# A change to a kernel

A Trainium2 kernel in Tile for eight cores. Each change is traced through the code before it is run; then its result is given, and at the end why.

## The inputs

From the reference program:

~~~python
D_MODEL = 2048
BATCH = 1
SEQ = 256
DEPTH = 1
CHUNK = 64
Q_BLOCK = 128
SB_HEAD_DIM = 128
SB_WIDTH = D_MODEL // 4
SB_HEADS = SB_WIDTH // SB_HEAD_DIM
FOX_HEAD_DIM = 128
FOX_WIDTH = D_MODEL // 4
FOX_HEADS = FOX_WIDTH // FOX_HEAD_DIM
RWKV_HEAD_DIM = 64
RWKV_WIDTH = D_MODEL // 2
RWKV_HEADS = RWKV_WIDTH // RWKV_HEAD_DIM
DECAY_LORA = 64
AAA_LORA = 64
GATE_LORA = 160
RWKV_IN = 3 * RWKV_WIDTH + DECAY_LORA + AAA_LORA + GATE_LORA
N_BRANCHES = 3
N_IN = 3 * SB_WIDTH + 3 * FOX_WIDTH + FOX_HEADS + RWKV_IN + N_BRANCHES * D_MODEL
D_FF = 4 * D_MODEL
RMS_EPS = 1e-6
RWKV_GN_EPS = 64e-5
kernel_name = 'hybrid_sb_fox_rwkv7_block'
_drawn_inputs = setup_float32
def setup_float32(seed: int = 0) -> dict:
    key = jax.random.key(0)
    ks = jax.random.split(key, 24)
    L, D = DEPTH, D_MODEL
    def nrm(k, shape, scale):
        return jax.random.normal(k, shape, jnp.float32) * scale
    return {
        'x': nrm(ks[0], (BATCH, SEQ, D), 1.0),
        'norm_mix_pre': 1.0 + nrm(ks[1], (L, D), 0.05),
        'norm_mix_post': 1.0 + nrm(ks[2], (L, D), 0.05),
        'norm_mlp_pre': 1.0 + nrm(ks[3], (L, D), 0.05),
        'norm_mlp_post': 1.0 + nrm(ks[4], (L, D), 0.05),
        'w_in': nrm(ks[5], (L, D, N_IN), D ** -0.5),
        'b_forget': 1.0 + nrm(ks[6], (L, FOX_HEADS), 0.5),
        'rwkv_mu': jax.random.uniform(ks[7], (L, RWKV_IN), jnp.float32),
        'rwkv_w0': nrm(ks[8], (L, RWKV_WIDTH), 0.5),
        'rwkv_w_up': nrm(ks[9], (L, DECAY_LORA, RWKV_WIDTH), 0.5 * DECAY_LORA ** -0.5),
        'rwkv_a0': nrm(ks[10], (L, RWKV_WIDTH), 0.1),
        'rwkv_a_up': nrm(ks[11], (L, AAA_LORA, RWKV_WIDTH), 0.5 * AAA_LORA ** -0.5),
        'rwkv_g_up': nrm(ks[12], (L, GATE_LORA, RWKV_WIDTH), GATE_LORA ** -0.5),
        'rwkv_k_k': 0.85 + nrm(ks[13], (L, RWKV_WIDTH), 0.05),
        'rwkv_k_a': 1.0 + nrm(ks[14], (L, RWKV_WIDTH), 0.05),
        'rwkv_r_k': nrm(ks[15], (L, RWKV_HEADS, RWKV_HEAD_DIM), 0.1),
        'rwkv_ln_w': 1.0 + nrm(ks[16], (L, RWKV_WIDTH), 0.05),
        'rwkv_ln_b': nrm(ks[17], (L, RWKV_WIDTH), 0.01),
        'w_branch_a': nrm(ks[18], (L, SB_WIDTH, D), SB_WIDTH ** -0.5),
        'w_branch_b': nrm(ks[19], (L, FOX_WIDTH, D), FOX_WIDTH ** -0.5),
        'w_branch_c': nrm(ks[20], (L, RWKV_WIDTH, D), RWKV_WIDTH ** -0.5),
        'w_out': nrm(ks[21], (L, D, D), D ** -0.5),
        'w_mlp_up': nrm(ks[22], (L, D, D_FF), D ** -0.5),
        'w_mlp_down': nrm(ks[23], (L, D_FF, D), D_FF ** -0.5),
    }
def setup_float32(seed=0):
    import zlib
    import numpy as np
    out = dict(_drawn_inputs(seed))
    spreads = {}
    factors = {'rwkv_k_k': 52.361, 'rwkv_ln_w': 2.799, 'rwkv_ln_b': 25.048}
    for name, (base, spread) in spreads.items():
        noise = np.random.default_rng([zlib.crc32(name.encode()), seed]).standard_normal(out[name].shape)
        drawn = base * np.exp(spread * noise) if base else spread * noise
        out[name] = __import__('jax').numpy.asarray(drawn.astype(out[name].dtype))
    for name, factor in factors.items():
        out[name] = (out[name] * factor).astype(out[name].dtype)
    return out
def setup_inputs():
    return {k: jnp.asarray(v).astype(jnp.bfloat16) for k, v in setup_float32(0).items()}
~~~

## The kernel

This version passes the check below. Parts that the changes do not touch are left out, as marked.

~~~python
import numpy as np
import concourse.bass as bass
from concourse import mybir
BF = mybir.dt.bfloat16
F32 = mybir.dt.float32
AF = mybir.ActivationFunctionType
OP = mybir.AluOpType
GROUPS = [list(range(8))]
D = 2048
EXPS = float(np.exp(-0.5))
LN2 = float(np.log(2.0))
def input_shard_spec():
    c = ("core_a", "core_b", "hbm")
    return {
        "rwkv_w0": (None, c), "rwkv_a0": (None, c), "rwkv_k_k": (None, c), "rwkv_k_a": (None, c),
        "rwkv_ln_w": (None, c), "rwkv_ln_b": (None, c), "rwkv_r_k": (None, c, None),
        "rwkv_w_up": (None, None, c), "rwkv_a_up": (None, None, c), "rwkv_g_up": (None, None, c),
        "w_branch_a": (None, None, c), "w_branch_b": (None, None, c), "w_branch_c": (None, None, c),
        "w_out": (None, c, None), "w_mlp_up": (None, None, c), "w_mlp_down": (None, c, None),
    }
def _constants():
    import ml_dtypes
# ... lines 23 to 41 left out
    m0 = ((j[:, None] // 2 == j[None, :] // 2) & (j[:, None] == j[None, :] + 1)).astype(np.float64)
    bf["gs"] = two(strict - m0.T)
    bf["hs"] = two(strict.T - m0)
    sel8 = np.zeros((128, 128))
# ... lines 46 to 77 left out
def kernel(tc, ins, outs):
    nc = tc.nc
    V, S, G, T = nc.vector, nc.scalar, nc.gpsimd, nc.tensor
# ... lines 81 to 89 left out
    SYNC = mybir.DependencyInfo(mybir.DependencyClass.Sync, mybir.DependencyReason.DATA)
    NOSYNC = mybir.DependencyInfo(mybir.DependencyClass.NoSync, mybir.DependencyReason.DATA)
    def after(inst, prev, info=NOSYNC):
        tc.add_manual_dep(inst.ins, prev.ins.name, info, reason="order")
        return inst
    from contextlib import ExitStack
    with ExitStack() as st:
# ... lines 97 to 102 left out
        def t1(shape, dt, name, tag=None):
            return ap_.tile(shape, dt, name=name, tag=tag or name)
        def psum(pool, shape, dt, tag):
            return pool.tile(shape, dt, name=tag, tag=tag)
        def MM(o=F32, w=512):
            return psum(mm, [128, w], o, "mm")
        def CH(o=F32, w=512):
            return psum(ch, [128, w], o, "ch")
        def AT(o=F32, w=512):
            return psum(at, [128, w], o, "at")
        last = {}
        def lane(name):
            def f(inst):
                if name in last:
                    after(inst, last[name])
                last[name] = inst
                return inst
            return f
        E, W, L, Q = lane("act"), lane("dve"), lane("pool"), lane("pe")
        bulks = []
        def bulk(dst, src, depth=5, gate=None):
            d = nc.sync.dma_start(out=dst, in_=src)
            if gate is not None:
                after(d, gate, SYNC)
            if len(bulks) >= depth:
                after(d, bulks[-depth], SYNC)
            bulks.append(d)
            return d
        def bulks_k(dst, src, n, step, depth=5, gate=None):
            for q in range(0, n, step):
                bulk(dst[:, q:q + step], src[:, q:q + step], depth, gate)
        def small(dst, src):
            return nc.sync.dma_start(out=dst, in_=src)
# ... lines 136 to 153 left out
        PC = {}
# ... lines 155 to 171 left out
        def C(name):
            o, w = off[name]
            return cb[:, o:o + w]
        def CF(name):
            o, w = foff[name]
            return cf[:, o:o + w]
        w_inr = w_in.rearrange("(k p) f -> p k f", p=128)
        wl = wp.tile([128, 2, 164], BF, name="wl")
        w_own = w_in[bass.ds(pid * 256, 256)].rearrange("(k p) f -> p k f", p=128)
        wda = wp.tile([128, 16, 128], BF, name="wda", tag="wbc")
        wra = [wp.tile([128, 2, 16, 128], BF, name="wra%d" % i, tag="wd%d" % i) for i in range(3)]
        wsl = [wra[i // 2][:, i % 2] for i in range(6)]
        WK, WR, WV, WQA, WKA, WVA = wsl
        def ldw(dst, c0):
            bulks_k(dst, w_inr[:, :, bass.ds(c0, 128)], 16, 4)
        bulks_k(wda, w_inr[:, :, 6148:6276], 16, 4)
        wup = wp.tile([128, 128], BF, name="wup")
        gup0 = wp.tile([128, 128], BF, name="gup0")
        gup1 = wp.tile([32, 128], BF, name="gup1")
# ... lines 191 to 197 left out
        wg = [wp.tile([128, 16, 256], BF, name="wg%d" % i, tag="wd3" if i == 0 else "wg%d" % i) for i in range(3)]
        def ldg(i):
            bulks_k(wg[i], w_inr[:, :, bass.ds(pid * 256 + 6436 + 2048 * i, 256)], 16, 4)
# ... lines 201 to 215 left out
        wba = wp.tile([128, 4, 256], BF, name="wba")
        wbb = wp.tile([128, 4, 256], BF, name="wbb")
        wbc = wp.tile([128, 8, 256], BF, name="wbc", tag="wbc")
# ... lines 219 to 224 left out
        wo = wp.tile([128, 2, D], BF, name="wo")
# ... lines 226 to 233 left out
        wu = wp.tile([128, 16, 1024], BF, name="wu")
# ... lines 235 to 249 left out
        pv = t1([128, 32], F32, "pv")
        pp = AT(BF, 1024)
        T.transpose(pp[:, 0:16], prow[:], ident[0:16, 0:16])
        V.tensor_copy(pv[:, 0:16], pp[:, 0:16])
        lastrs = [None]
        def rsq(o, i, eps=0):
            a = S.activation(o, i, AF.Ln, bias=epst[:, eps:eps + 1])
            lastrs[0] = S.activation(o, o, AF.Exp, scale=-0.5)
            return a
# ... lines 259 to 276 left out
        RB = t1([128, 256], F32, "RB")
        def proj(o, w, k0=0, k1=16):
            return [T.matmul(o, w[:, k, 0:128], uT[:, k], start=k == 0, stop=k == 15) for k in range(k0, k1)]
        def proj_iter(o, w):
            for k in range(16):
                yield T.matmul(o, w[:, k, 0:128], uT[:, k], start=k == 0, stop=k == 15)
        def fill(g, n):
            for _ in range(n):
                m_ = next(g, None)
                if m_ is not None:
                    Q(m_)
        def shifted(w, mu_, outt, nm):
# ... lines 289 to 291 left out
            def post(a=True, b=True):
                if a:
                    W(V.tensor_tensor(zr[:, 1:257], ps[:, 0:256], RB[:], OP.mult))
                if not b:
                    return
                tmp = wk.tile([128, 256], BF, name="shtmp", tag="shtmp")
                W(V.tensor_scalar(tmp[:], zr[:, 1:257], OM(mu_), None, OP.mult))
                W(V.scalar_tensor_tensor(outt[:], zr[:, 0:256], P(mu_), tmp[:], OP.mult, OP.add))
# ... lines 300 to 302 left out
        for m_ in proj(pw_, wda, 0, 4):
            Q(m_)
        prb = AT()
        for h in range(2):
            dg = wk.tile([128, 128], F32, name="dg", tag="dg")
# ... lines 308 to 311 left out
        for m_ in proj(pw_, wda, 4, 16):
            Q(m_)
        pp2 = AT(BF, 1024)
        ppt = T.transpose(pp2[:, 0:r], prow2[0:r, :], ident[0:r, 0:r])
        V.tensor_copy(pv[:, 16:16 + r], pp2[:, 0:r])
        om = t1([128, 32], F32, "om")
        V.tensor_scalar(om[:, 16:16 + r], pv[:, 16:16 + r], -1.0, 1.0, OP.mult, OP.add)
        def P(name):
            return pv[:, PC[name]:PC[name] + 1]
        def OM(name):
            return om[:, PC[name]:PC[name] + 1]
# ... lines 323 to 325 left out
        def opened(outs_, n):
            return tc.collective(replica_groups=GROUPS, shared_outs=outs_, sems=n)
        def send(cc, i, dst, src, **kw):
            inc = cc.remote_dma_broadcast_einops(dst, src, remote_sem=cc.sems[i], **kw)
            cc.wait_inc(cc.sems[i], inc, acquire=[dst])
# ... lines 331 to 354 left out
        def hs(h):
            return slice(64 * h, 64 * h + 64)
        uN = [t1([128, 16, 128], BF, "uN%d" % h, "xt%d" % h) for h in range(2)]
        def unorm(i0, i1):
            for i in range(i0, i1):
                h, q = i // 4, i % 4
                L(G.tensor_tensor(uN[h][:, q * 4:q * 4 + 4], uT[:, q * 4:q * 4 + 4, h * 128:h * 128 + 128],
                                  RB[:, h * 128:h * 128 + 128].unsqueeze(1).to_broadcast([128, 4, 128]), OP.mult))
# ... lines 363 to 393 left out
        E(S.activation(gam[:], gd[:], AF.Exp, scale=-EXPS / 2))
        pp3 = AT(BF, 1024)
        Q(T.transpose(pp3[:, 0:3], prow3[:], ident[0:3, 0:3]))
        W(V.tensor_copy(pv[:, 16 + r:18 + r], pp3[:, 0:2]))
        W(V.tensor_scalar(pv[:, 18 + r:19 + r], pp3[:, 2:3], 0.5, None, OP.mult))
        plA = AT()
        for b, (o, c0, m) in enumerate([(plA[:, 0:256], 0, 128), (plA[0:36, 256:512], 128, 36)]):
            for k in range(2):
# ... lines 402 to 436 left out
        def pairs(o, lhs, rhs, start=True, stop=True):
            r_ = []
            for c in range(4):
                for h in range(2):
                    r_.append(Q(T.matmul(o[hs(h), c], lhs[hs(h), c], rhs[hs(h), c], start=start, stop=stop and (start or c == 3))))
            return r_
# ... lines 443 to 450 left out
        pkm = pairs(psK3, kt, ar)
        ptk = AT(BF, 1024)
        ptk4 = ptk[:, 0:768].rearrange("p (s c n) -> p s c n", s=3, c=4)
        def totok(si, src):
            for c in range(4):
                for h in range(2):
                    Q(T.transpose(ptk4[hs(h), si, c], src[hs(h), c, 0:64], ident[hs(h), hs(h)]))
        for i, src in enumerate([ar, kt, bt]):
            totok(i, src)
        NE = wk.tile([128, 4, 64], BF, name="NE", tag="NEa")
        W(V.tensor_tensor(NE[:], psB3[:, :, 0:64], bc4(C("lt0")), OP.mult))
        A = wk.tile([128, 4, 64], BF, name="A", tag="A")
        W(V.tensor_tensor(A[:], psL3, bc4(C("sl")), OP.mult))
        Gs = t1([128, 4, 64], BF, "Gs", "tka")
        W(V.tensor_tensor(Gs[:], psB3[:, :, 0:64], bc4(C("gs")), OP.mult))
        Hs = t1([128, 4, 64], BF, "Hs", "kka")
        W(V.tensor_tensor(Hs[:], psL3, bc4(C("hs")), OP.mult))
        KM = t1([128, 4, 128], BF, "KM")
        BB = t1([128, 4, 128], BF, "BB")
# ... lines 470 to 479 left out
        Y = wk.tile([128, 4, 128], BF, name="Yr", tag="Yr")
# ... lines 481 to 484 left out
        def seed(o, src, start=True):
            for h in range(2):
                Q(T.matmul(o[hs(h)], ident[hs(h), hs(h)], src[hs(h)], start=start, stop=False))
        def elim(lv, NE, A):
            NEn = An = NT = None
            if lv < 5:
# ... lines 491 to 495 left out
                NEn = wk.tile([128, 4, 64], BF, name="NE%d" % lv, tag="NE%d" % (lv % 2))
                W(V.tensor_tensor(NEn[:], pC, bc4(C("lt%d" % (lv + 1))), OP.mult))
            if lv < 4:
# ... lines 499 to 503 left out
                An = wk.tile([128, 4, 64], BF, name="A", tag="A")
                S.activation(An[:], pA, AF.Copy)
                if lv in (1, 3):
                    NT = t1([128, 4, 64], BF, "NT%d" % lv, "av" if lv == 1 else "kk")
                    W(V.tensor_tensor(NT[:], pA, bc4(C("ltt%d" % (lv + 1))), OP.mult))
            return NEn, An, NT
        def merge(NT, NE, lv):
            pM = v3(CH())
            pairs(pM, NT, NE)
            M = t1([128, 4, 64], BF, "M%d" % lv)
            S.activation(M[:], pM, AF.Copy)
            return M
        def elimY(lv, NE, Y):
# ... lines 517 to 522 left out
            if lv < 2:
                Yn = wk.tile([128, 4, 128], BF, name="Yr", tag="Yr")
                S.activation(Yn[:], pY_, AF.Copy)
            else:
                Yn = t1([128, 4, 128], BF, "TAX") if lv == 3 else wk.tile([128, 4, 128], BF, name="Yr", tag="Yr")
# ... lines 528 to 534 left out
        def gate_iter(b, h, bank):
            g3 = bank()[:, 0:256].rearrange("p (m n) -> p m n", m=2)
            yield g3
            for m in range(2):
                for k in range(16):
                    yield T.matmul(g3[:, m], wg[b][:, k, m * 128:m * 128 + 128], uN[h][:, k], start=k == 0, stop=k == 15)
# ... lines 541 to 551 left out
        S.activation(Y[:, :, 64:128], pX, AF.Copy)
        psA = AT()
        Q(T.matmul(psA[0:16, :], C("g16"), lrecv[:], start=True, stop=True))
        lsum = t1([16, 512], BF, "lsum")
# ... lines 556 to 561 left out
        Y = elimY(0, NE, Y)
# ... lines 563 to 569 left out
        Y = elimY(1, NE1, Y)
        fill(gK, 3)
        M45 = merge(NT4, NE5, 4)
        Y = elimY(2, M23, Y)
        fill(gK, 8)
        pf = AT()
        for h in range(2):
            Q(T.matmul(pf[:, h:h + 1], lf[32:36, 1, h * 128:(h + 1) * 128], onef[32:36], start=True, stop=True))
# ... lines 578 to 589 left out
        p00 = next(g00)
        zb = AT()
        z3 = zb[:, 0:384].rearrange("p (b n) -> p b n", b=3)
        skeys = [(0, 0), (0, 1), (1, 1)]
        za = t1([128, 3, 128], F32, "za")
        def scores():
            for b, (kb, qb) in enumerate(skeys):
                Q(T.matmul(z3[:, b], kT[:, kb * 128:kb * 128 + 128], qT[:, qb * 128:qb * 128 + 128], start=True, stop=True))
        TAX = elimY(3, M45, Y)
# ... lines 599 to 610 left out
        ST = [None]
# ... lines 612 to 621 left out
            def post():
                s_ = t1([128, 64], BF, "ST%d" % (c + 1))
                W(V.tensor_scalar(s_[:], pS[:, 0:64], gam[:, c:c + 1], None, OP.mult))
                ST.append(s_)
            return post
        def ymat(c):
            for h in range(2):
                o = pY[hs(h), c * 64:c * 64 + 64]
                Q(T.matmul(o, KM[hs(h), c, 64:128], vtok[hs(h), c], start=True, stop=False))
                Q(T.matmul(o, BB[hs(h), c, 64:128], TAX[hs(h), c, 64:128], start=False, stop=c == 0))
                if c > 0:
                    Q(T.matmul(o, RT[hs(h), c], ST[c][hs(h)], start=False, stop=True))
        va = t1([128, 2, 128], BF, "va")
        pvv = MM()
        def values(h, k0, k1):
            for k in range(k0, k1):
                Q(T.matmul(pvv[:, h * 128:(h + 1) * 128], uT[:, k, h * 128:(h + 1) * 128], WVA[:, k], start=k == 0, stop=k == 15))
# ... lines 639 to 641 left out
        MT = t1([128, 4, 64], BF, "MT")
# ... lines 643 to 645 left out
        RT = t1([128, 4, 64], BF, "RT")
# ... lines 647 to 649 left out
        W(V.scalar_tensor_tensor(zs[:, 2, 1:256], lf[:, 1, 0:255], P("mu_g1"), zs[:, 2, 1:256], OP.mult, OP.add))
        fz = AT()
        f3 = fz[:, 0:384].rearrange("p (b n) -> p b n", b=3)
        pbon = CH()
# ... lines 654 to 683 left out
        values(0, 0, 8)
        bt_ = AT()
        b3 = bt_[:, 0:384].rearrange("p (b n) -> p b n", b=3)
        for b in (2, 0, 1):
# ... lines 688 to 718 left out
        fill(g00, 10)
        pbt = AT(BF, 1024)
        for b in range(3):
            Q(T.transpose(pbt[:, b * 128:b * 128 + 128], pb[:, b], ident))
        def gate_mm(b, h, bank):
            r_ = list(gate_iter(b, h, bank))
            return r_[0], r_[1:]
# ... lines 726 to 742 left out
        W(V.tensor_copy(pT_[:], pbt[:, 0:384].rearrange("p (b n) -> p b n", b=3)))
        py = AT()
        Q(T.matmul(py[:, 0:128], va[:, 0], aT[:, 0], start=True, stop=False))
        Q(T.matmul(py[:, 0:128], va[:, 0], pT_[:, 0], start=False, stop=True))
# ... lines 747 to 776 left out
        def gate_tanh(b, h, g3):
            if gts[h] is None:
                gts[h] = t1([128, 3, 2, 128], F32, "gts%d" % h, "gts")
            E(S.activation(gts[h][:, b], g3, AF.Tanh, scale=0.5))
        def gate_post(b, h, g3):
            gsc = gscs[:, b - 1]
            E(S.activation(gsc, g3, AF.Abs))
            yield
            E(S.activation(gsc, gsc, AF.Exp, scale=-1.0))
            yield
            E(S.activation(gsc, gsc, AF.Ln, bias=1.0))
            yield
            W(V.scalar_tensor_tensor(gsc, g3, 0.0, gsc, OP.min, OP.subtract))
            yield
            E(S.activation(gts[h][:, b], gsc, AF.Exp))
            yield
        E(S.preload_act_table_set(SET0))
        gate_tanh(0, 0, p00)
        gate_tanh(1, 0, p10)
        g3, m20 = gate_mm(2, 0, CH)
        Q(m20[0])
        gate_tanh(2, 0, g3)
        gn = t1([128, 3, 256], BF, "gn")
        xs0 = t1([128, 2], F32, "xs0")
        ev = wp.tile([128, 2, 2, 8, 128], BF, name="ev", tag="wd0")
        eva, evc = ev[:, 0], ev[:, 1]
        recv_ = wp.tile([128, 2, 8, 256], BF, name="recv", tag="wd2")
        recv = [recv_[:, h] for h in range(2)]
        hT = [t1([128, 8, 2, 8, 16], BF, "hT%d" % h) for h in range(2)]
        hTf = [t[:].rearrange("p r c q i -> p r (c q i)") for t in hT]
        blkA = ExitStack()
        ca = blkA.enter_context(opened([eva[:, 0], eva[:, 1], evc[:, 0], evc[:, 1], recv[0], recv[1], hTf[0], hTf[1]], 10))
        for h in range(2):
            send(ca, h, eva[:, h], ya[:, h * 128:h * 128 + 128], repeat="R p f -> S p R f")
            send(ca, 8 + h, evc[:, h], yl[h][:], repeat="R p f -> S p R f")
        def rows_out(*args):
            return list(rows_gen(*args))
        def rows_gen(cc, si, h, lhs, nk, w, dst, name, sc, lanes=False, cuts=(2, 4)):
            part = t1([128, D], BF, name, "part%d" % h)
            lo = 0
            for cb_ in range(4):
                if h and not lanes and cb_ == 3:
                    mms = []
                    for j in range(2):
                        po = (MM, CH)[j]()
                        c0 = 256 * j
                        for k in range(nk):
                            m_ = T.matmul(po[:, 0:256], lhs(k), w(k, cb_)[:, c0:c0 + 256], start=k == 0, stop=k == nk - 1)
                            if mms:
                                after(m_, mms[-1])
                            mms.append(m_)
                        cs_ = slice(1536 + c0, 1792 + c0)
                        if j:
                            S.activation(part[:, cs_], po[:, 0:256], AF.Copy, scale=sc)
                        else:
                            W(V.tensor_scalar(part[:, cs_], po[:, 0:256], sc, None, OP.mult))
                else:
                    po = CH() if lanes and cb_ in ((2, 3), (0, 1, 2, 3))[h] else MM()
                    mms = [T.matmul(po[:], lhs(k), w(k, cb_), start=k == 0, stop=k == nk - 1) for k in range(nk)]
                    cs_ = slice(cb_ * 512, cb_ * 512 + 512)
                    if cb_ % 2 == 0:
                        (W if lanes or h else (lambda i: i))(V.tensor_scalar(part[:, cs_], po[:], sc, None, OP.mult))
                    else:
                        evac[0] = (E if lanes else (lambda i: i))(S.activation(part[:, cs_], po[:], AF.Copy, scale=sc))
                if cb_ + 1 in cuts:
                    hi = cb_ + 1
                    cc_, dst_ = (cc[0], dst[0]) if isinstance(cc, list) else (cc, dst)
                    send(cc_, si + cuts.index(hi), dst_[32 * lo:32 * hi], part[:, 512 * lo:512 * hi],
                         rearrange="R (S i) (q f) -> S (q i) R f", sizes=dict(q=2 * (hi - lo), i=16))
                    lo = hi
                yield mms
        evac = [None]
        def reduce(rcv):
            pr = AT()
            return pr, [T.matmul(pr[:, 0:256], ident, rcv[:, rr], start=rr == 0, stop=rr == 7) for rr in range(8)]
        vrl = []
        def vreduce(rcv, W, h):
            a = t1([128, 2, 256], F32, "vr%d" % h, "part%d" % h)
            W(V.tensor_tensor(a[:], rcv[:, 0:2], rcv[:, 2:4], OP.add))
            for i in range(4, 8, 2):
                W(V.tensor_tensor(a[:], a[:], rcv[:, i:i + 2], OP.add))
            W(V.tensor_tensor(a[:, 0], a[:, 0], a[:, 1], OP.add))
            return a[:, 0]
        mT = [t1([128, 2, 128], BF, "mT%d" % h) for h in range(2)]
        def branch(h):
            p = CH()
            p4 = p[:].rearrange("p (b m n) -> p b m n", b=2, m=2)
            mms = []
            for b, wb in enumerate([wba, wbb]):
                for m in range(2):
                    for k in range(4):
                        mms.append(T.matmul(p4[:, b, m], wb[:, k, m * 128:m * 128 + 128], eva[:, h, 4 * b + k], start=k == 0, stop=k == 3))
            gm = t1([128, 2, 2, 128], F32, "gm", "gm")
            if h:
                W(V.scalar_tensor_tensor(gm[:, 0], gts[h][:, 0], 1.0, p4[:, 0], OP.add, OP.mult))
                W(V.scalar_tensor_tensor(gm[:, 1], gts[h][:, 1], 2.0, p4[:, 1], OP.mult, OP.mult))
            else:
                W(V.scalar_tensor_tensor(gm[:], gts[h][:, 0:2], 1.0, p4, OP.add, OP.mult))
            pc = CH()
            pc2 = pc[:, 0:256].rearrange("p (m n) -> p m n", m=2)
            mms2 = []
            for m in range(2):
                for k in range(8):
                    mms2.append(T.matmul(pc2[:, m], wbc[:, k, m * 128:m * 128 + 128], evc[:, h, k], start=k == 0, stop=k == 7))
            yield mms, mms2
            gc = t1([128, 2, 128], F32, "gc", "bon")
            if h:
                G.tensor_tensor(gm[:, 0], gm[:, 0], gm[:, 1], OP.add)
            else:
                W(V.tensor_tensor(gm[:, 0], gm[:, 0], gm[:, 1], OP.add))
            if h:
                W(V.scalar_tensor_tensor(gc[:], gts[h][:, 2], 2.0, pc2, OP.mult, OP.mult))
            else:
                W(V.scalar_tensor_tensor(gc[:], gts[h][:, 2], 1.0, pc2, OP.add, OP.mult))
            yield
            W(V.tensor_tensor(mT[h][:], gc[:], gm[:, 0], OP.add))
            yield
        x2 = [t1([128, 256], F32, "x2%d" % h, ["x20", "cs"][h]) for h in range(2)]
        hls = []
        def midnorm(h, W, E, mid=lambda: None):
            st = AT()
            g2 = T.matmul(st[:, 3:4], CF("gsum"), xs0[:, h:h + 1], start=True, stop=True)
            pr = vreduce(recv[h], W, h)
            ss = wk.tile([128, 3], F32, name="ss", tag="ss")
            scr = t1([128, 256], F32, "scr", "lb")
            E(S.activation(scr[:], pr, AF.Square, scale=float(D ** -0.5), accum_out=ss[:, 0:1]))
            pm = t1([128, 256], F32, "pm%d" % h, ["pe", "za"][h])
            W(V.tensor_tensor(pm[:], pr, gn[:, 0], OP.mult))
            scr2 = t1([128, 256], F32, "scr2", "sp")
            E(S.activation(scr[:], pm[:], AF.Square, scale=float(D ** -0.5), accum_out=ss[:, 2:3]))
            vrl.append(W(V.scalar_tensor_tensor(scr2[:], pm[:], 2.0 / D, xres[:, h], OP.mult, OP.mult, accum_out=ss[:, 1:2])))
            yield [g2]
            g1 = T.matmul(st[:, 0:3], CF("gsum"), ss[:], start=True, stop=True)
            rs = wk.tile([128, 4], F32, name="rs", tag="rs")
            E(rsq(rs[:, 0:1], st[:, 0:1]))
            last["act"] = lastrs[0]
            mid()
            sc_ = wk.tile([128, 4], F32, name="sc_", tag="sc_")
            W(V.tensor_copy(sc_[:], st[:, 0:4]))
            W(V.scalar_tensor_tensor(rs[:, 1:2], sc_[:, 2:3], rs[:, 0:1], sc_[:, 1:2], OP.mult, OP.add))
            W(V.scalar_tensor_tensor(rs[:, 2:3], rs[:, 1:2], rs[:, 0:1], sc_[:, 3:4], OP.mult, OP.add))
            E(rsq(rs[:, 3:4], rs[:, 2:3]))
            last["act"] = lastrs[0]
            W(V.scalar_tensor_tensor(x2[h][:], pm[:], rs[:, 0:1], xres[:, h], OP.mult, OP.add))
            yield [g1]
            hh = wk.tile([128, 256], BF, name="hh", tag="hh")
            W(V.scalar_tensor_tensor(hh[:], x2[h][:], rs[:, 3:4], gn[:, 1], OP.mult, OP.mult))
            pht = AT(BF, 1024)
            tr = [T.transpose(pht[:, c * 128:c * 128 + 128], hh[:, c * 128:c * 128 + 128], ident) for c in range(2)]
            hl = t1([128, 256], BF, "hl%d" % h)
            hls.append(E(S.activation(hl[:], pht[:, 0:256], AF.Copy)))
            send(ca, 6 + h, hTf[h], hl[:], repeat="R p f -> S p R f")
            yield tr
        def warmup(n, bank=MM):
            pw_ = bank()
            return [T.matmul(pw_[:], ident, cb[:, 0:512], start=True, stop=True) for _ in range(n)]
        def chain(*groups):
            for a, b in zip(groups, groups[1:]):
                after(b[0], a[-1])
        wof = lambda k, c: wo[:, k, c * 512:c * 512 + 512]
        B0 = branch(0)
        b0, b0c = next(B0)
        next(B0)
        next(B0)
        g01, m01 = gate_mm(0, 1, CH)
        pgm3 = []
        def gain(i):
            pgn = AT()
            pgm3.append(T.matmul(pgn[:, 0:256], C("sel8")[0:8], grow[:, i], start=True, stop=True))
            W(V.tensor_copy(gn[:, i], pgn[:, 0:256]))
        for h in range(2):
            scr = t1([128, 256], BF, "scr", "ksq")
            E(S.activation(scr[:], xres[:, h], AF.Square, scale=float(D ** -0.5), accum_out=xs0[:, h:h + 1]))
        gain(0)
        gain(1)
        w0 = rows_out(ca, 2, 0, lambda k: mT[0][:, k], 2, wof, recv[0], "pto0", 0.5, True)
        bulks_k(wu[:, 5:16], wur[:, 5:16], 11, 1, 6, evac[0])
        gain(2)
        gate_tanh(0, 1, g01)
        E(S.preload_act_table_set(SET6))
        g11, m11 = gate_mm(1, 1, CH)
        gp1 = gate_post(1, 1, g11)
        next(gp1), next(gp1), next(gp1)
        g21, m21 = gate_mm(2, 1, MM)
        gp2 = gate_post(2, 1, g21)
        M0 = midnorm(0, W, E, lambda: next(gp2))
        g2 = next(M0)
        next(gp1), next(gp1)
        next(gp2)
        gs = next(M0)
        next(gp2)
        B1 = branch(1)
        b1, b1c = next(B1)
        next(gp2)
        next(gp2)
        tr = next(M0)
        next(B1)
        next(B1)
        hid = [t1([128, 8, 128], BF, "hid%d" % h, ["lf", "hid1"][h]) for h in range(2)]
        def up_mm(h, fg):
            pu = MM()
            one = []
            for f in range(4):
                ff = fg * 4 + f
                for q in range(8):
                    for c in range(2):
                        k = q * 2 + c
                        one.append(T.matmul(pu[:, f * 128:f * 128 + 128], wu[:, k, ff * 128:ff * 128 + 128],
                                            hT[h][:, :, c, q, :], start=k == 0, stop=k == 15))
            return pu, one
        def up_act(h, fg, pu):
            rl = wk.tile([128, 512], BF, name="rl", tag="rl")
            S.activation(rl[:], pu[:], AF.Relu)
            rl4 = rl[:].rearrange("p (f t) -> p f t", f=4)
            after(V.tensor_tensor(hid[h][:, fg * 4:fg * 4 + 4], rl4, rl4, OP.mult), vrl[1])
        wm1 = warmup(2, AT)
        pu0, u0 = up_mm(0, 0)
        w1 = rows_out(ca, 4, 1, lambda k: mT[1][:, k], 2, wof, recv[1], "pto1", 0.5, True)
        chain(m20, b0, b0c, m01[:12], pgm3[:2], w0[0])
        chain(w0[3], pgm3[2:], m01[12:], m11, g2, m21, b1[:4], gs, b1[4:], b1c, tr, wm1, w1[0])
        wd = [None] * 4
        def loadd(i, gate):
            wd[i] = wp.tile([128, 8, 512], BF, name="wdn%d" % i, tag="wd%d" % i)
            bulks_k(wd[i], wdr[:, :, i * 512:i * 512 + 512], 8, 2, 3, gate)
        loadd(0, evac[0])
        loadd(1, evac[0])
        M1 = midnorm(1, W, E)
        g2 = next(M1)
        up_act(0, 0, pu0)
        pu0, u0b = up_mm(0, 1)
        u0 += u0b
        up_act(0, 1, pu0)
        gs = next(M1)
        tr = next(M1)
        chain(w1[3], u0[:38], g2, u0[38:104], gs, u0[104:])
        for a, b in zip(u0, u0[1:]):
            after(b, a)
        loadd(2, hls[1])
        loadd(3, hls[1])
        cxs = [None]
        recv2 = [None] * 2
        D0 = rows_gen(cxs, 0, 0, lambda k: hid[0][:, k], 8, lambda k, c: wd[c][:, k], recv2, "dpart0", 1.0)
        blkA.close()
        recv2[:] = [t1([128, 8, 256], BF, "recv2%d" % h, "xt%d" % h) for h in range(2)]
        fin_ = t1([128, 2, D], BF, "fin", "uT")
        fin = [fin_[:, h] for h in range(2)]
        blkB = ExitStack()
        cx = blkB.enter_context(opened([recv2[0][:], recv2[1][:], fin[0], fin[1]], 8))
        wdf = lambda k, c: wd[c][:, k]
        def store(h, cs_):
            return nc.sync.dma_start(out=out[0, h * 128:(h + 1) * 128, cs_], in_=fin[h][:, cs_])
        def lastnorm(h):
            if h:
                pr, rm = reduce(recv2[h])
                pr = pr[:, 0:256]
            else:
                pr, rm = vreduce(recv2[h], W, h), []
            ss = wk.tile([128, 3], F32, name="ss", tag="ss")
            scr = t1([128, 256], F32, "scr", "lb")
            S.activation(scr[:], pr, AF.Square, scale=float(D ** -0.5), accum_out=ss[:, 0:1])
            pm = t1([128, 256], F32, "pmb%d" % h, ["pe", "za"][h])
            W(V.tensor_tensor(pm[:], pr, gn[:, 2], OP.mult))
            st = AT()
            gs = [T.matmul(st[:, 0:1], CF("gsum"), ss[:, 0:1], start=True, stop=True)]
            yield rm, gs
            rs = wk.tile([128, 4], F32, name="rs", tag="rs")
            rsq(rs[:, 0:1], st[:, 0:1])
            fb = t1([128, 256], BF, "fb%d" % h)
            W(V.scalar_tensor_tensor(fb[:], pm[:], rs[:, 0:1], x2[h][:], OP.mult, OP.add))
            for j in range(2):
                cs_ = slice(1024 * j, 1024 * j + 1024)
                send(cx, [2, 6][h] + j, fin[h][:, cs_], fb[64 * j:64 * j + 64], repeat="R (q i) f -> S (R i) (q f)", sizes=dict(q=4))
                if h:
                    store(h, cs_)
        cxs[0] = cx
        d0 = [next(D0), next(D0)]
        chain(u0, d0[0][:3], tr, d0[0][3:], d0[1])
        for fg in range(2):
            pu1, u1 = up_mm(1, fg)
            up_act(1, fg, pu1)
            chain(d0[1], u1)
        d0 += list(D0)
        D1 = rows_gen(cx, 4, 1, lambda k: hid[1][:, k], 8, wdf, recv2[1], "dpart1", 1.0, False, (3, 4))
        d1 = [next(D1)]
        N0 = lastnorm(0)
        rm, gs = next(N0)
        d1 += list(D1)
        list(N0)
        for j in range(2):
            after(store(0, slice(1024 * j, 1024 * j + 1024)), evac[0], SYNC)
        chain(d0[3], d1[0], d1[1], d1[2], gs, d1[3])
        wm2 = warmup(6)
        N1 = lastnorm(1)
        rm1, gs1 = next(N1)
        list(N1)
        chain(d1[3], wm2, rm1, gs1)
        blkB.close()
~~~

## The check

Each version is built for the chip and then run in the instruction-level simulator with its race detector on. The run must end, and the outputs must be finite and agree with the reference within bounds. A version can fail by a data race, a semaphore race, a deadlock, NaN or inf, wrong values, a read of memory that it has not written, or a refusal by the build. The simulator fills memory that was never written with NaN and refuses most reads of bytes that still belong to an earlier tile. Tile gives a tile its slot at its first write; tiles of one tag take their slots in the order in which the code first writes them, while other ready work may be reordered; a deadlock over slots is found when the kernel is built.

## Change 1, to the kernel above

~~~diff
--- before.py
+++ after.py
@@ -989,11 +989,11 @@
             S.activation(rl[:], pu[:], AF.Relu)
             rl4 = rl[:].rearrange("p (f t) -> p f t", f=4)
             after(V.tensor_tensor(hid[h][:, fg * 4:fg * 4 + 4], rl4, rl4, OP.mult), vrl[1])
-        wm1 = warmup(2, AT)
+        wm1 = warmup(8, AT)
         pu0, u0 = up_mm(0, 0)
         w1 = rows_out(ca, 4, 1, lambda k: mT[1][:, k], 2, wof, recv[1], "pto1", 0.5, True)
         chain(m20, b0, b0c, m01[:12], pgm3[:2], w0[0])
-        chain(w0[3], pgm3[2:], m01[12:], m11, g2, m21, b1[:4], gs, b1[4:], b1c, tr, wm1, w1[0])
+        chain(w0[3], pgm3[2:], m01[12:], m11, g2, m21, b1[:4], gs, b1[4:], b1c, wm1[:5], tr, wm1[5:], w1[0])
         wd = [None] * 4
         def loadd(i, gate):
             wd[i] = wp.tile([128, 8, 512], BF, name="wdn%d" % i, tag="wd%d" % i)
~~~

### Trace

1. The diff has two hunks' worth of lines in one place.
 - `wm1 = warmup(8, AT)`: eight matmuls instead of two, all into one tile of tag "at" (one PSUM bank).
 - The second `chain`: the tail `b1c, tr, wm1, w1[0]` becomes `b1c, wm1[:5], tr, wm1[5:], w1[0]`. It touches the PE order of the warmup tile and of `pht`, the transposes' tile, also of tag "at".
 - No semaphore, shape or DMA line is altered.

2. Is the added matmul legal? `warmup` calls `bank()` once, then runs `T.matmul(pw_[:], ident, cb[:, 0:512], start=True, stop=True)` n times. The output is [128, 512] F32, 2048 bytes, one bank per partition, which the Trainium skill sets as the limit of a matmul output. Operands are the same constants as before. Each starts its own group and nothing reads `pw_`, so eight writes leave no partial sum anyone needs. The slices have 5 and 3 elements, so `b[0]` and `a[-1]` exist in `chain`.

3. The edges that `chain` draws: for each neighbouring pair, `after(b[0], a[-1])`. Around the change these are:
 - `wm1[0]` after `b1c[15]` (2 m by 8 k = 16 matmuls in `mms2`);
 - `tr[0]` after `wm1[4]`;
 - `wm1[5]` after `tr[1]` (two transposes, c = 0 and 1);
 - the first matmul of `w1[0]` after `wm1[7]`.
 Within `wm1` all eight write the same bytes, so the write-after-write dependency runs 0, 1, ..., 7 in code order. Hence `wm1[4]` follows `wm1[0]`.

4. Do the data dependencies alone close a loop? `tr` reads `hh`, made from `x2[0]`, `rs` and `gn`; these come from `gs`, which is earlier in the chain than `b1[4:]`. `wm1` reads only constants. So `b1c`, `wm1[0..4]`, `tr[0..1]`, `wm1[5..7]`, `w1[0]` is acyclic as far as data goes. `w1` needs `mT[1]`, from `branch(1)`, not from `tr`. That leaves the slots.

5. Code order of first writes for tag "at" in this stretch:
 - `gain(0)`, `gain(1)`, `gain(2)`: `pgn`, three tiles, first written by `pgm3[0..2]`;
 - `M0` first step: `st`, first written by `g2`;
 - `tr = next(M0)`: `pht = AT(BF, 1024)`, first written by `tr[0]`;
 - `wm1 = warmup(8, AT)`: `pw_`, first written by `wm1[0]`.
 `tr = next(M0)` stands above `wm1 = warmup(...)`, so `pht` comes before `pw_`.

6. What does the changed chain ask? `wm1[0]` must come before `tr[0]`, through `wm1[4]`. Tiles of one tag get their first write in code order: `pw_` takes its slot only after `pht` has taken its own, and `pht` takes it at `tr[0]`. Put together: `tr[0]` waits for `wm1[4]`; `wm1[4]` waits for `wm1[0]`; `wm1[0]` waits for `pw_`'s slot, which waits for `tr[0]`. That is a closed loop. It does not depend on the number of "at" slots, since the order of the tag is what blocks, not a shortage.

7. Could such inverted order be ordinary here? The other chains give a test:
 - `m01[12:]` is placed after `w0[3]` although built earlier, but `g01`'s CH tile gets its first write at `m01[0]`, ahead of `w0`'s CH tiles.
 - `u0` is built before `w1` yet chained after it; `pu0` is of tag "mm", while `w1` has `lanes` true and h = 1, so all four banks are CH. No inversion.
 - In the later chains `g2` and `gs` of `M1` write an "at" tile built after `wm1`, in order.
 - `gs` among `d1` is "at" against "mm".
 So every printed chain interleaves different tags, or one tag in code order; the unchanged `tr, wm1` did as well. Only the new edge turns two tiles of the same tag round.

8. Other places: `tr` delayed by five matmuls only delays `hl` and `send(ca, 6, ...)`; its semaphore count is untouched. The PE write to `pw_` and the ScalarE read of `pht` lie in different live tiles, hence different banks. Nothing here fails.

9. Weighing: values, memory and semaphores stay sound. The loop of step 6 holds on every schedule and is met while the kernel is built, before any run. The remaining doubt is whether the scheduler would let `pw_` take a slot ahead of `pht`; under the stated order it cannot. The forecast is a slot deadlock found at the build.

Verdict before the run: it deadlocks (chance of passing: 8 in 100).

### Result

The version deadlocked.

~~~text
concourse.bass_interp.DeadlockException: Deadlock detected!
Core 0, ins I-1463, InstMatmult from kernel.py::925 deadlocked waiting for instruction I-1480, InstMatmult from kernel.py::932 to start in instruction I-1463
Core 0, ins I-1464, InstMatmult from kernel.py::925 deadlocked waiting for instruction I-1463, InstMatmult from kernel.py::925 to start in instruction I-1464
Core 0, ins I-1466, InstActivation from kernel.py::927 deadlocked waiting for instruction I-1463, InstMatmult from kernel.py::925 to complete in instruction I-1466
Core 0, ins I-1466, InstActivation from kernel.py::927 deadlocked waiting for instruction I-1464, InstMatmult from kernel.py::925 to complete in instruction I-1466
Core 0, ins I-1467, InstRemoteDMABroadcastHostgenTriggerAnt from kernel.py::329 deadlocked waiting for instruction I-1466, InstActivation from kernel.py::927 to complete in instruction I-1467
Core 0, ins I-1468, InstRemoteWaitInc from kernel.py::330 deadlocked waiting for instruction I-1467, InstRemoteDMABroadcastHostgenTriggerAnt from kernel.py::329 to complete in instruction I-1468
Core 0, ins I-1476, InstMatmult from kernel.py::932 deadlocked waiting for instruction I-1463, InstMatmult from kernel.py::925 to start in instruction I-1476
Core 0, ins I-1477, InstMatmult from kernel.py::932 deadlocked waiting for instruction I-1476, InstMatmult from kernel.py::932 to start in instruction I-1477
Core 0, ins I-1477, InstMatmult from kernel.py::932 deadlocked waiting for instruction I-1463, InstMatmult from kernel.py::925 to start in instruction I-1477
Core 0, ins I-1478, InstMatmult from kernels/kernel.p
~~~

## Trying a fix

Step 6 found it. I-1463 is `tr[0]` and waits for I-1480, `wm1[4]`; I-1476, `wm1[0]`, waits for I-1463. The repair must first write the five early warmups' tile before `pht`, while the other three take a tile of their own after it.

~~~diff
--- before.py
+++ after.py
@@ -970,4 +970,5 @@
         next(gp2)
         next(gp2)
+        wm1 = warmup(5, AT)
         tr = next(M0)
         next(B1)
@@ -990,5 +991,5 @@
             rl4 = rl[:].rearrange("p (f t) -> p f t", f=4)
             after(V.tensor_tensor(hid[h][:, fg * 4:fg * 4 + 4], rl4, rl4, OP.mult), vrl[1])
-        wm1 = warmup(8, AT)
+        wm1 += warmup(3, AT)
         pu0, u0 = up_mm(0, 0)
         w1 = rows_out(ca, 4, 1, lambda k: mT[1][:, k], 2, wof, recv[1], "pto1", 0.5, True)
~~~

The "at" tiles are now first written in the order `st`, five-warmup tile, `pht`, three-warmup tile, the order of `chain`. Each warmup tile is finished on its own side of `tr`, so neither must outlive `pht`, whatever the slot count. One extra "at" allocation reuses a slot and adds no space. A changed schedule elsewhere remains the main risk, and it looks small. Chance of passing: 91 in 100.

The patched version passed the check.

The run confirms that the deadlock is gone with the five-and-three split around `tr`; the patched version was not run on a chip. The patch cures the fault, with all eight warmups kept and no edge added, at the price of a second "at" tile. The try's "must first write" is too strong: that order is needed only while both tiles keep tag "at". Nor is the second tile shown to be needed: one tile of eight warmups created above `tr = next(M0)` would also be first written before `pht`. That form was not run, and the number of "at" slots is in left-out lines.

## Why change 1 failed

The rule that decides the case is the stated one: tiles of one tag are first written in the order in which the code writes them. A manual edge that asks for the reverse between two such tiles closes a loop. Before the change the chain order `tr, wm1` agreed with the code order, `tr = next(M0)` above `wm1 = warmup(2, AT)`, and that agreement protected these lines.

On a chip. The build stops while the instructions are being ordered, so no program exists and nothing reaches a chip.

The trace in hindsight. The forecast was right. Steps 5 and 6 decided it, and they hold.

Step 4 says of `x2[0]`, `rs` and `gn` that "these come from `gs`"; `gn` comes from `gain`, through `pgm3`. Step 7 says "`gs` among `d1` is "at" against "mm""; with h = 1 and `lanes` false, the last block also uses a `CH` tile, through `po = (MM, CH)[j]()`. Neither affects the ring.

The failing run settles the doubt in step 9 about whether `pw_` could go first, and the patched version passes once five warmups are created above `pht`. The claim in step 6 that slot count does not matter is not run.

To carry over. When a manual order edge is added or moved, list the tiles of each pool tag in code order of first write, and check that the new edges, taken together with the dependencies that they join, never ask the first write of a later tile of one tag to come before that of an earlier one.
